# A change to a kernel

A Trainium2 kernel in raw Bass. Each change is traced through the code before it is run; then its result is given, and at the end why.

## The inputs

From the reference program:

~~~python
D_MODEL = 1024
BATCH = 1
SEQ = 512
DEPTH = 2
HEAD_DIM = 64
ROPE_DIMS = HEAD_DIM // 4
ROPE_THETA = 500000.0
Q_BLOCK = 128
CONV_W = 3
CONV_WIDTH = 512
DIFF_HEADS = 4
DIFF_V_DIM = 2 * HEAD_DIM
NSA_HEADS = 8
NSA_GROUPS = 2
NSA_HPG = NSA_HEADS // NSA_GROUPS
CMP_BLOCK = 32
CMP_STRIDE = 16
SEL_BLOCK = 64
SEL_TOPK = 16
N_LOCAL_SEL = 2
WINDOW = 512
PHI_HIDDEN = 128
BRANCH_WIDTH = 512
N_BRANCHES = 3
D_FF = 2816
ALPHA = (2 * DEPTH) ** 0.25
BETA = (8 * DEPTH) ** -0.25
LN_EPS = 1e-5
NEG = -1e30
BIG = 1e30
COL_SIZES = (CONV_WIDTH, CONV_WIDTH, CONV_WIDTH,
             DIFF_HEADS * 2 * HEAD_DIM, DIFF_HEADS * 2 * HEAD_DIM, DIFF_HEADS * DIFF_V_DIM,
             NSA_HEADS * HEAD_DIM, 6 * NSA_GROUPS * HEAD_DIM, N_BRANCHES * NSA_HEADS,
             N_BRANCHES * D_MODEL)
D_IN = sum(COL_SIZES)
SPLIT_POINTS = tuple(int(c) for c in np.cumsum(COL_SIZES)[:-1])
N_MIXERS = 2
N_A_LAYERS = (DEPTH + 1) // 2
N_B_LAYERS = DEPTH // 2
RMS_EPS = 1e-6
def setup_inputs(seed=0):
    out = dict(first_inputs(seed))
    for name, value in second_inputs(seed + 1).items():
        if name != "x":
            out[name + "_2"] = value
    return out
def setup_inputs(seed=0):
    import zlib
    import numpy as np
    out = dict(_drawn_inputs(seed))
    spreads = {}
    factors = {'diff_lambda': 2.957,
     'diff_subln': 6.569,
     'ffn_conv_b': 3.234,
     'a_gate_b_2': 8.0,
     'b_w1_2': 8.0,
     'b_w2_2': 8.0,
     'b_a0_2': 3.055,
     'b_a1_2': 3.023,
     'b_a2_2': 3.154,
     'b_gn_b_2': 8.0,
     'nsa_cmp_pos': 4.416,
     'a_conv_b_2': 3.256,
     'a_b_out_2': 3.48}
    for name, (base, spread) in spreads.items():
        noise = np.random.default_rng([zlib.crc32(name.encode()), seed]).standard_normal(out[name].shape)
        drawn = base * np.exp(spread * noise) if base else spread * noise
        out[name] = __import__('jax').numpy.asarray(drawn.astype(out[name].dtype))
    for name, factor in factors.items():
        out[name] = (out[name] * factor).astype(out[name].dtype)
    return out
~~~

## The kernel

This version passes the check below. Parts that the changes do not touch are left out, as marked.

~~~python
import concourse.bass as bass
from concourse import mybir
from concourse.alu_op_type import AluOpType as ALU
from contextlib import ExitStack
import math
import numpy as np
F32 = mybir.dt.float32
F32R = mybir.dt.float32r
ACT = mybir.ActivationFunctionType
AXX = mybir.AxisListType.X
P = 128
S = 512
D = 1024
KT = D // P
ST = S // P
DEPTH = 2
# ... lines 17 to 22 left out
NCMP = (S - CMP_BLOCK) // CMP_STRIDE + 1
# ... lines 24 to 29 left out
RING = 4
# ... lines 31 to 41 left out
CPL = B_DOWN + C_DOWN
# ... lines 43 to 60 left out
for _name, _n in (("ident", P), ("lane", P), ("maskneg", P), ("mean", P), ("cmask", ST * NCMP),
                  ("cvalid", ST * NCMP), ("cos", S), ("sin", S), ("eps", 1)):
# ... lines 63 to 73 left out
RC = S // P
QU = 4
CH = 64
NC = S // CH
# ... lines 78 to 80 left out
C_LRU_IN, C_LRU_GATE, C_LRU_OUT = 16, 4, 8
C_RKV, C_LORA, C_RWO = 24, 4, 8
C_MQ, C_MK, C_MV, C_MO = 8, 8, 8, 8
HALF = F2T // 2
C_HUP, C_HDN = HALF, 2 * KT
B_MV1 = C_MV // 2 + C_MQ
B_MO = C_MV + C_MQ
B_MFF = B_MO + C_MO
C_TAIL = B_MFF + 2 * (C_HUP + C_HDN)
B_LRU = DEPTH * CPL
B_K0 = B_LRU + C_LRU_IN + C_LRU_GATE
B_LRU_OUT = B_K0 + C_MK
B_TAIL0 = B_LRU_OUT + C_LRU_OUT
B_K1 = B_TAIL0 + C_TAIL
B_RWKV = B_K1 + C_MK
B_LORA = B_RWKV + RING
B_V = B_RWKV + KT + C_LORA
B_R = B_V + KT
# ... lines 99 to 112 stand in the diff
for _name, _n in (("ln", 2 * 6 * KT), ("mem_norm", KT), ("conv_w", 4 * KT), ("conv_b", KT), ("b_in", 2 * KT),
                  ("gate_b", 2 * KT), ("lam", KT), ("b_out", KT), ("mu", 6 * KT), ("w0", KT), ("a0", KT), ("k_k", KT),
                  ("k_a", KT), ("r_k", KT), ("gn_g", KT), ("gn_b", KT), ("rms_eps", 1), ("gn_eps", 1)):
# ... lines 116 to 120 left out
for _name, _n in (("mask1", 2 * CH), ("mask2", 2 * CH), ("upper", SUB), ("lower", SUB), ("reset", S), ("ones", P), ("sel", NHR + 30)):
# ... lines 122 to 152 left out
def build(nc, a, out, stop=None):
    ctx = ExitStack()
    with ctx:
# ... lines 156 to 159 left out
        ps = ctx.enter_context(nc.psum_tensor("ps", [P, 8, 512], F32))
# ... lines 161 to 166 left out
        sb("arena", [P, ARENA, S])
        def over(name, first, n, dt=F32):
            return nc.alloc_sbuf_tensor_at(name, [P, n, S], dt, offset=arena_base + first * S * 4)[:]
        ring, RL = both("ring", [P, RING, CHUNK])
        RHF, RH = both("rounded", [P, RING, CHUNK])
        X, XL = over("X", 0, KT), over("X_lo", 0, KT, F32R)
        AH = over("source_hi", 8, KT, F32R)
        XH, XHF = AH, AH.bitcast(F32)
# ... lines 175 to 182 left out
        def tiles(*parts):
# ... lines 184 to 188 left out
        YH = tiles(over("Y_hi_a", 28, 4, F32R), over("Y_hi", 16, 8, F32R))
        YLs = tiles(over("Y_lo_a", 44, 4, F32R), over("Y_lo_b", 24, 4, F32R), over("Y_lo_c", 36, 4, F32R))
        RS = sb("RS", [P, S])
        G0 = tiles(over("G0_a", 68, 5), over("G0_b", 53, 3))
        GATES = G0 + tiles(over("G1_a", 64, 4), over("G1_b", 32, 4), over("G2_a", 48, 4), over("G2_b", 40, 2), over("G2_c", 52, 1)) + [RS[:]]
        M, ML = G0, tiles(over("M_lo_a", 68, 5, F32R), over("M_lo_b", 53, 3, F32R))
        MR = tiles(over("M_hi", 56, KT, F32R))
# ... lines 196 to 199 left out
        N, NL = over("N", 56, KT), over("N_lo", 56, KT, F32R)
# ... lines 201 to 230 left out
        used = sem("used")
        x_in = [sem(f"x_in{h}") for h in range(4)]
# ... lines 233 to 280 left out
        MIXED = sb("MIXED", [P, KT, S])
# ... lines 282 to 293 left out
        VSGF = VSG[:].rearrange("p t n -> p (t n)")
        CSF = CS[:].rearrange("p t h n -> p (t h n)")
        cos0 = CCOL["cos"][0]
# ... lines 297 to 302 stand in the diff
        TURNING = [t.rearrange("p n s -> p (n s)").rearrange("p (l i c x) -> p l i c x", l=2, i=2, c=NC)
                   for t in (Y[:, 0:KT, :], Z[:, 8:16, :], Z[:, 16:24, :], YL[:, 0:KT, :])]
        def by_pair(t, swapped):
# ... lines 306 to 319 left out
        DIAG = [t.rearrange("p (e n t) -> p e n t", e=2, n=KT)[:, e]
                for t in (VSGF[:, 0:S], VSGF[:, S:2 * S], LEF[:, 0:S], LEF[:, S:2 * S]) for e in range(2)]
# ... lines 322 to 371 left out
        OUT_AT = {i: at for at, i in enumerate((2, 4, 6, 8, 10, 12))}
        FACTOR_AT = {i: at for at, i in enumerate((2, 4, 6, 7, 8, 10, 12))}
        IN_AT = {i: at for at, i in enumerate((0, 3, 5, 9, 11))}
        TOKENS = [slice(h * S // 2, h * S // 2 + S // 2) for h in range(2)]
# ... lines 376 to 386 left out
        lru_in = sem("lru_in")
# ... lines 388 to 397 left out
        src_hi, src_lo = sem("src_hi"), sem("src_lo")
# ... lines 399 to 401 left out
        mix = sem("mix")
# ... lines 403 to 411 left out
            "kp",
            "y", "yc", "center", "sq", "var", "root", "yn", "yt", "out", "hi", "s")}
# ... lines 414 to 419 stand in the diff
            for j in range(RING):
                sp.dma_start(ring[:, j, :], a["weights"][j]).then_inc(landed[j], 16)
                if j == 0:
                    for h in range(KT // 2):
                        two = slice(2 * h, 2 * h + 2)
                        sp.dma_start(X[:, two, :], a["x"][:, two, :]).then_inc(x_in[h], 16)
            sp.dma_start(CST[:], a["cst"]).then_inc(cst_in, 16)
            sp.dma_start(PAR2[:], a["par2"]).then_inc(par2_in, 16)
            def quads(first, end):
                with sp.Fori(first, end) as q:
                    for j in range(RING):
                        sp.wait_ge(used, q * RING + (j + 1 - RING))
                        sp.dma_start(ring[:, j, :], a["weights"][bass.ds(q * RING + j, 1)]
                                     .rearrange("a p c -> (a p) c")).then_inc(landed[j], 16)
            quads(1, B_RWO // RING)
            sp.wait_ge(rw["diag"], 2 * NC * 16)
            sp.wait_ge(rw["back"], 32)
            for c in range(NC):
# ... lines 438 to 443 stand in the diff
                for part in range(4):
                    cols = slice(part * D // 4, part * D // 4 + D // 4)
                    if j or part:
                        sp.wait_ge(rw["back"], 32 + (3 * j + part) * 16)
                    done = landed[j] if part == 3 else rw["back"]
                    sp.dma_start(ring[:, j, cols], a["weights"][B_RWO + j][:, cols]).then_inc(done, 16)
            quads(B_RWO // RING + 1, N_CHUNKS // RING)
            for h in range(2):
                for i, n in enumerate((0, 4)):
                    sp.wait_ge(xr2, 6 * KT + 2 * h + i + 1)
                    sp.dma_start(out[:, n:n + 2, TOKENS[h]], X[:, n:n + 2, TOKENS[h]]).then_inc(out_done, 16)
            sp.wait_ge(out_done, 2 * KT // 2 * 16)
        @block.tensor
        def _(pe):
            mm = nc.tensor.matmul
            def arrived(quad, j):
                pe.wait_ge(landed[j], quad * 16 + 16)
# ... lines 461 to 464 left out
            def warm(bank, n, t=CST):
                for _ in range(n):
                    mm(ps[:, bank, :], cst("mean"), t[:, 0:S], start=True, stop=True)
            def tile(t, k):
                return t[k] if isinstance(t, list) else t[:, k, :]
            def w(j, k):
                return ring[:, j, k * P:k * P + P]
# ... lines 472 to 480 left out
            def high_first(split, bank, hi, lo, rounded, at, ready, base, step=1, banks_free=None, lanes=RING - 1, lag=1):
# ... lines 482 to 501 left out
                for j in range(lanes, RING):
                    if banks_free is not None:
                        pe.wait_ge(banks_free[0], banks_free[1] + (j + 1))
                    product(split + j, j, bank + j, hi, lo)
            def first_quad(split, bank, hi, lo, ready, base, step=1, banks_free=None, lanes=RING - 1, before=None, skewed=False, late=None):
# ... lines 507 to 531 left out
                for j in range(lanes, RING):
                    if banks_free is not None:
                        pe.wait_ge(banks_free[0], banks_free[1] + (j + 1))
                    product(split + j, j, bank + j, hi, lo)
            def product(split, j, bank, hi, lo, between={}):
                for k in range(KT):
                    weights_at(split, j, k)
                    if k in between:
                        between[k]()
                    ins = three(ps[:, bank, :], wh(j, k), wl(j, k), tile(hi, k), tile(lo, k), k == 0, k == KT - 1)
                ins.then_inc(used, 1)
            def tokens(split, j, part, n, bank=0):
                pe.wait_ge(w_lo, split + 1)
                for t in range(ST):
                    for e in range(2):
                        k, c = 2 * part + e, slice(t * P, t * P + P)
                        ins = three(ps[:, bank + t, 0:n], XH[:, k, c], XL[:, k, c], RH[:, j, e * 512:e * 512 + n],
                                    RL[:, j, e * 512:e * 512 + n], k == 0, k == KT - 1)
                ins.then_inc(used, 1)
            def shift(l, i):
                pe.wait_ge((x1pre, x2pre)[i], l * RING + RING + 1)
                mm(ps[:, 4, :], cst("mean"), X[:, 0, :], start=True, stop=True).then_inc(ln["sums"], 1)
# ... lines 554 to 573 left out
            def sums_of(l, i, n):
                at, last = l * 2 + i, n == KT - 1
                pe.wait_ge(ln["xc"], at * KT + n + 1)
                ins = by_block(7, X[:, n, :], False, last)
# ... lines 578 to 642 left out
            for l in range(DEPTH):
# ... lines 644 to 649 left out
                rounded, at = (src_hi, 0) if l == 0 else (ln["hi"], KT)
                high_first(W0, 0, XH, XL, rounded, at, x_ready, l * 16, 2, (zc, l * C_Z), 1 if l == 0 else RING - 1)
                with pe.Fori(1, Z_DQ // RING) as i:
                    for j in range(RING):
                        pe.wait_ge(zc, l * C_Z + i * RING + (j + 1))
                        product(W0 + i * RING + j, j, j, XH, XL)
# ... lines 656 to 771 left out
                for i in range(2):
                    if i == 1:
                        shift(l, 1)
                    for n in range(4):
# ... lines 776 to 780 left out
                        for c in range(3):
                            f = 3 * n + c
                            pe.wait_ge(up_h, l * FT + min(8 * c + 8, FT) + 2)
                            pe.wait_ge(w_lo, W0 + (i * 12 + n_split(B_DOWN) + f + 1))
# ... lines 785 to 865 left out
            def tail(l):
# ... lines 867 to 870 left out
                def values(c):
                    half, j = c // RING, c % RING
                    pe.wait_ge(w_lo, n_split(B + c + half * C_MQ) + 1)
# ... lines 874 to 886 left out
                pe.wait_ge(scaled, 4 + C_LRU_IN + l * KT + KT)
# ... lines 888 to 921 left out
                for c in range(KT):
                    h = c // MT
                    if c >= 4:
                        pe.wait_ge(src_lo, SRC[f"o{l}"] + c - 3)
# ... lines 926 to 933 left out
                for h in range(2):
                    U = B + B_MFF + h * (C_HUP + C_HDN)
                    gemm(U, C_HUP, AH, NL, mup_r, l * F2T + h * HALF, SRC[f"up{l}"] if h == 0 else None, 4, 5 + 6 * l if h == 0 else None, lag=2)
                    def down(i, n):
                        pe.wait_ge(t_ready, i * 4 + (l * 32 + 16 + h * KT + n + 1))
                        for c in range(2):
                            j = (2 * n + c) % RING
                            pe.wait_ge(mup, l * F2T + h * HALF + 8 * c + 8)
                            pe.wait_ge(w_lo, i * 8 + (n_split(U + C_HUP) + 2 * n + c + 1))
# ... lines 943 to 957 left out
                for t in range(2):
                    for c in range(2):
                        j = 2 + c
                        pe.wait_ge(w_lo, n_split(U + C_HUP) + 14 + c + 1)
# ... lines 962 to 972 left out
            gemm(B_LRU, C_LRU_IN, AH, NL, scaled, 0, SRC["lru_in"], 0, 0, third=mem_squares)
            for c in range(C_LRU_GATE):
                half = c // 2
                pe.wait_ge(lru_dve, LRU_CONV + 4 * half + 4)
                arrived((B_LRU + C_LRU_IN + c) // RING, c)
                if c == 0:
                    pe.wait_ge(rms_std, 2)
                if c == 1:
                    pe.wait_ge(scaled, 4 + C_LRU_IN)
# ... lines 982 to 994 left out
            gemm(B_LRU_OUT, C_LRU_OUT, AH, ZL2[:, 16:24, :], t_ready, 0, SRC["lru_out"], skewed=True)
# ... lines 996 to 1011 left out
            def key_tile(n, first=0, end=KT):
                c = key_chunk(n)
                if first == 0:
                    arrived(c // RING, c % RING)
# ... lines 1016 to 1032 left out
            def key_step(k, n):
                pe.wait_ge(mix, k + 1)
                if k == 0:
                    pe.wait_ge(rkv, n + 1)
                    arrived(B_RWKV // RING, n)
# ... lines 1038 to 1053 left out
            arrived(QL, 0)
            for k in range(KT):
                pe.wait_ge(mix, 2 * KT + k + 1)
# ... lines 1057 to 1060 left out
            arrived(QL, 1)
            for k in range(KT):
                pe.wait_ge(mix, 3 * KT + k + 1)
# ... lines 1064 to 1078 left out
            def value_tile(n, first=0, end=KT):
                c = B_V + n
                if first == 0:
                    pe.wait_ge(rkv, 4 + KT if 1 <= n < RING else KT + n + 1)
                    arrived(c // RING, c % RING)
# ... lines 1084 to 1089 left out
            arrived(QL, 2)
# ... lines 1091 to 1102 left out
            pe.wait_ge(mix, 5 * KT)
# ... lines 1104 to 1147 left out
            value_tile(5, 0, 4)
            diagonal_grams(7)
# ... lines 1150 to 1156 stand in the diff
                    pe.wait_ge(rw["bv"], n - 1)
                mm(ps[:, 4 + n % 2, :], cst2("ones"), TMP[n % 2], start=True, stop=True).then_inc(rw["bonus"], 1)
            for n in range(KT):
                c = B_R + n
                if n < RING:
# ... lines 1162 to 1171 stand in the diff
                c, L = u // 2, u % 2
                return LANES[L], QU * L, slice(c * CH, c * CH + CH), c
# ... lines 1174 to 1310 left out
            gemm(B_RWO, C_RWO, AH, OUT_LOW, t_ready, 32, SRC["rwo"], before=(QU, last_turned), skewed=True,
# ... lines 1312 to 1315 left out
        def _(act):
            av = nc.scalar.activation
            def round_chunk(quad, j):
                act.wait_ge(landed[j], quad * 16 + 16)
                av(RH[:, j, FRONT], ring[:, j, FRONT], ACT.Copy).then_inc(w_hi_half, 1)
                av(RH[:, j, BACK], ring[:, j, BACK], ACT.Copy).then_inc(w_hi, 1)
            def ahead(quad, j, end=None):
                if end is None or quad * RING + j + 3 < end:
                    round_chunk(quad + (j + 3) // RING, (j + 3) % RING)
            def last_slot(quad):
                round_chunk(quad, RING - 1)
            def unit_slot(j):
                act.wait_ge(rw["back"], 32 + (3 * j + 3) * 16)
                round_chunk(B_RWO // RING, j)
            def round_run(quad, before):
                act.wait_ge(used, before)
                for j in range(RING - 1):
                    round_chunk(quad, j)
            def squared(l, i, n):
# ... lines 1335 to 1340 left out
                av(SQ[n % 2], X[:, n, :], ACT.Square).then_inc(ln["act"], 1)
            def layer_norm(l, i, bias, following):
# ... lines 1343 to 1349 left out
                if at == 2 * DEPTH - 1:
                    act.wait_ge(par2_in, 16)
                    for n in range(KT):
                        act.wait_ge(s["y"], at * KT + n + 1)
                        av(X[:, n, :], X[:, n, :], ACT.Identity, bias=par(bias, n, 1)).then_inc(xr2, 1)
                        if n >= 1:
                            av(SQX[:, n - 1, :], X[:, n - 1, :], ACT.Square).then_inc(rms_sq, 1)
                        act.wait_ge(xr2, n + 1)
                        av(AH[:, n, :], X[:, n, :], ACT.Copy, scale=par2("ln", n, 1)).then_inc(src_hi, 1)
                    av(SQX[:, KT - 1, :], X[:, KT - 1, :], ACT.Square).then_inc(rms_sq, 1)
                else:
                    for n in range(KT):
                        act.wait_ge(s["y"], at * KT + n + 1)
                        av(XH[:, n, :], X[:, n, :], ACT.Identity, bias=par(bias, n, 1)).then_inc(s["hi"], 1)
# ... lines 1364 to 1371 left out
            for j in range(RING - 1):
                round_chunk(0, j)
                if j == 0:
                    for n in range(KT):
                        if n % 2 == 0:
                            act.wait_ge(x_in[n // 2], 16)
                        av(XH[:, n, :], X[:, n, :], ACT.Copy).then_inc(src_hi, 1)
# ... lines 1379 to 1562 left out
            def split_in(residual, gain, first=0, end=KT + 1, slot_at=None):
                for n in range(first, end):
                    if slot_at is not None and n == slot_at[1]:
                        last_slot(slot_at[0])
                    if n < KT:
                        act.wait_ge(xr2, residual * KT + n + 1)
                        av(AH[:, n, :], X[:, n, :], ACT.Copy, scale=gain[:, n:n + 1]).then_inc(src_hi, 1)
                    if n >= 1:
                        av(SQX[:, n - 1, :], X[:, n - 1, :], ACT.Square).then_inc(rms_sq, 1)
# ... lines 1572 to 1577 left out
            def out_tiles(first, i, gain, bank=0, bias=None):
                for n in range(KT):
# ... lines 1580 to 1583 left out
                    if bias is None:
                        squared(i, n, o)
                        av(N[:, n, :], o, ACT.Copy, scale=gain[:, n:n + 1]).then_inc(t_ready, 1)
                    else:
                        squared(i, n, o, bias=par2(bias, n, 1))
                        av(N[:, n, :], o, ACT.Identity, scale=gain[:, n:n + 1], bias=GB[:, n:n + 1]).then_inc(t_ready, 1)
# ... lines 1590 to 1593 left out
            def copies(first, tiles, dst, at, done, func=ACT.Copy, cols=S, bias=None, bank=0, split=True, end=None):
# ... lines 1595 to 1601 left out
                with act.Fori(0, tiles // RING - (end is not None)) as i:
                    quad(i)
                if end is not None:
                    quad(tiles // RING - 1)
            def rounded(hi, src, ready, base):
                for n in range(KT):
                    act.wait_ge(ready, base + n + 1)
                    av(hi[:, n, :], src[:, n, :], ACT.Copy).then_inc(src_hi, 1)
            def tail(l):
# ... lines 1611 to 1661 left out
                for c in range(KT):
                    act.wait_ge(m_o, l * KT + c + 1)
                    av(AH[:, c, :], ps[:, c % 4, :], ACT.Copy).then_inc(src_hi, 1)
# ... lines 1665 to 1667 left out
                for h in range(2):
                    U = B + B_MFF + h * (C_HUP + C_HDN)
                    def up_squares(i, *tiles):
                        for j in tiles:
# ... lines 1672 to 1690 left out
                    for c in range(C_HDN - (2 if l == 1 and h == 1 else 0)):
                        act.wait_ge(used, U + C_HUP + c + 1)
                        ahead((U + C_HUP + c) // RING, c % RING, B + C_TAIL)
                        if c % 2:
# ... lines 1695 to 1697 left out
                            else:
# ... lines 1699 to 1701 left out
                                squared(6 + 6 * l, n, N[:, n, :])
                                av(N[:, n, :], N[:, n, :], ACT.Copy, scale=gain(l, 5)[:, n:n + 1])
# ... lines 1704 to 1708 left out
                for t in range(2):
                    act.wait_ge(t_ready, 4 + 32 + 24 + KT - 1 + t + 1)
                    av(SQ2[(KT - 1) % 2][:, TOKENS[t]], N[:, KT - 1, TOKENS[t]], ACT.Square).then_inc(rms_sq, 1)
                    av(N[:, KT - 1, TOKENS[t]], N[:, KT - 1, TOKENS[t]], ACT.Copy, scale=gain(l, 5)[:, KT - 1:KT])
# ... lines 1713 to 1715 left out
                for t in range(2):
                    for i, n in enumerate((6, 2)):
                        act.wait_ge(in_add, len(IN_AT) + 2 * t + i + 1)
                        act.dma_start(out[:, n:n + 2, TOKENS[t]], X[:, n:n + 2, TOKENS[t]]).then_inc(out_done, 16)
            act.dma_start(MN, a["mem"]).then_inc(mem_in, 16)
            def lru_tiles(*tiles):
                for n in tiles:
                    act.wait_ge(scaled, 4 + n + 1)
                    av(Z[:, n, :], Z[:, n, :], ACT.Gelu_apprx_tanh if n < KT else ACT.Identity, bias=par2("b_in", n, 1)).then_inc(lru_in, 1)
            for c in range(C_LRU_IN):
                if c == RING + 1:
                    root(0, 7)
                act.wait_ge(used, B_LRU + c + 1)
                if c:
                    ahead((B_LRU + c) // RING, c % RING, B_LRU + C_LRU_IN)
# ... lines 1731 to 1752 left out
            def lru_gates(c):
                act.wait_ge(used, B_LRU + C_LRU_IN + c + 1)
# ... lines 1755 to 1758 left out
            def lru_out_high(*tiles):
                for n in tiles:
                    act.wait_ge(lru_dve, KT + 8 * (n // 4) + 4 + n % 4 + 1)
                    av(AH[:, n, :], Z[:, 16 + n, :], ACT.Copy).then_inc(src_hi, 1)
            LRU_OUT_QUAD = B_LRU_OUT // RING
            for half in range(2):
                tiles = range(4 * half, 4 * half + 4)
# ... lines 1766 to 1768 left out
                for n in tiles:
# ... lines 1770 to 1773 left out
                for n in tiles:
                    av(N[:, n, :], Y[:, n, :], ACT.Exp, scale=LRU[:, 1, n:n + 1]).then_inc(lru_ea, 1)
# ... lines 1776 to 1778 left out
                for n in tiles:
                    act.wait_ge(lru_dve, KT + 8 * half + n % 4 + 1)
                    av(Z[:, 8 + n, :], Z[:, 8 + n, :], ACT.Sqrt).then_inc(lru_m, 1)
            round_chunk(LRU_OUT_QUAD, 0)
            lru_out_high(4, 5)
            round_chunk(LRU_OUT_QUAD, 1)
            lru_out_high(6, 7)
            round_chunk(LRU_OUT_QUAD, 2)
            last_slot(LRU_OUT_QUAD)
            out_tiles(B_LRU_OUT, 2, gain(0, 1), bias="b_out")
            tail(0)
            act.dma_start(CST2[:, 0:NCST2], a["cst2"]).then_inc(cst2_in, 16)
            for n in range(KT):
                act.wait_ge(xr2, 3 * KT + n + 1)
                av(SQX[:, n, :], X[:, n, :], ACT.Square).then_inc(rms_sq, 1)
# ... lines 1794 to 1799 stand in the diff
                av(KH[n], by_chunk(o), ACT.Copy)
                av(AR[:, 1, n, :], o, ACT.Copy, scale=par2("k_k", n, 1))
                if n == 0:
                    act.wait_ge(keys_moved, 16)
                if n == RING:
                    act.wait_ge(kk["sum"], 1)
                av(KSQ[:, n % RING, :], o, ACT.Square, scale=par2("k_k", n, 1)).then_inc(rkv, 1)
            for n in range(RING):
                key_copied(n)
# ... lines 1809 to 1816 left out
            for n in range(KT):
# ... lines 1818 to 1820 left out
                    act.wait_ge(rw["lora_a"], n + 1)
                else:
                    act.wait_ge(used, B_LORA + 3)
# ... lines 1824 to 1831 stand in the diff
            def exps(n):
                act.wait_ge(cum, n + 1)
                av(MID[:, 0, n, :], MID[:, 0, n, :], ACT.Exp, scale=K0)
# ... lines 1835 to 1880 left out
            diagonal(5)
            diagonal(6)
            values(4)
# ... lines 1884 to 1891 stand in the diff
                              SOLVE[:, i].rearrange("p s t -> p (s t)")).then_inc(rw["back"], 16)
            def diagonals():
                act.wait_ge(rw["back"], 16)
                for c in range(NC):
                    for h in range(2):
                        act.dma_start(DIAG[c][h * HD:h * HD + HD, 0:QU, :],
                                      D2[0, c // 2, :, h, c % 2 * CH:c % 2 * CH + CH].rearrange("n p t -> p n t")).then_inc(rw["diag"], 16)
            def bias(n):
# ... lines 1900 to 1907 stand in the diff
            def unit(u):
                c, L = u // 2, u % 2
# ... lines 1910 to 1944 left out
            def output_high(u):
# ... lines 1946 to 1950 left out
                else:
                    ins.then_inc(src_hi, QU)
# ... lines 1953 to 1985 left out
            out_tiles(B_RWO, 8, gain(1, 1))
            tail(1)
        @block.vector
        def _(dve):
            v = nc.vector
            tt, ts, stt = v.tensor_tensor, v.tensor_scalar, v.scalar_tensor_tensor
            def remainder(lo, whole, hi, done, each=1):
                tt(lo, whole, hi, ALU.subtract).then_inc(done, each)
# ... lines 1994 to 1996 left out
            def layer_norm(l, i, gain, bias, done, each):
                s, at = ln, l * 2 + i
                def less(*tiles):
                    for n in tiles:
                        tt(X[:, n, :], X[:, n, :], ps[:, 4, :], ALU.subtract)
                def low(n):
                    if at == 2 * DEPTH - 1:
                        dve.wait_ge(src_hi, HI0 + SRC["lru_in"] + n + 1)
                        stt(NL[:, n, :], X[:, n, :], par2("ln", n, 1), XHF[:, n, :], ALU.mult, ALU.subtract).then_inc(src_lo, 1)
                    else:
                        dve.wait_ge(s["hi"], at * KT + n + 1)
                        stt(XL[:, n, :], X[:, n, :], par(bias, n, 1), XHF[:, n, :], ALU.add, ALU.subtract).then_inc(done, each)
# ... lines 2009 to 2020 left out
                for t in range(KT + 2):
# ... lines 2022 to 2024 left out
                    if t < KT:
                        stt(X[:, t, :], X[:, t, :], par(gain, t, 1), ps[:, 6, :], ALU.mult, ALU.mult).then_inc(s["y"], 1)
                    if t + 2 < KT:
                        less(t + 2)
            def whole_residual(l, i, ready, each, done):
                s, at = ln, l * 2 + i
                xl = XL.bitcast(F32)
                sum_x, sum_q, SHIFT = [ps[:, b, :] for b in (5, 6, 7)]
                for n in range(RING):
                    product = ps[:, n, :]
                    dve.wait_ge(used, ready + each * (n + 1))
                    stt(product, xl[:, n, :], ALPHA, product, ALU.mult, ALU.add)
                    dve.drain()
                    stt(X[:, n, :], XHF[:, n, :], ALPHA, product, ALU.mult, ALU.add).then_inc(done, 1)
# ... lines 2039 to 2041 left out
                for n in range(RING):
                    tt(X[:, n, :], X[:, n, :], SHIFT, ALU.subtract).then_inc(s["xc"], 1)
# ... lines 2044 to 2046 left out
                def shifted_low(n):
                    stt(X[:, n, :], xl[:, n, :], ALPHA, SHIFT, ALU.mult, ALU.subtract)
                dve.drain()
                tt(sum_x, X[:, 0, :], X[:, 1, :], ALU.add)
# ... lines 2051 to 2053 left out
                for n in (2, 3):
                    dve.drain()
                    tt(sum_x, sum_x, X[:, n, :], ALU.add)
                    squares(n)
                for n in range(RING, KT):
                    product, high = ps[:, n - RING, :], XHF[:, n, :]
                    last = n == KT - 1
                    if last:
                        dve.drain()
                        stt(X[:, n, :], high, ALPHA, X[:, n, :], ALU.mult, ALU.add)
                    dve.wait_ge(used, ready + each * (n + 1))
                    if not last:
                        stt(product, high, ALPHA, product, ALU.mult, ALU.add)
                    dve.drain()
                    tt(X[:, n, :], X[:, n, :], product, ALU.add).then_inc(s["xc"], 1)
                    if n < KT - 2:
                        dve.drain()
                        ins = tt(RS[:] if n == KT - 3 else sum_x, sum_x, X[:, n, :], ALU.add)
# ... lines 2072 to 2118 left out
            for n in range(KT):
                dve.wait_ge(src_hi, n + 1)
# ... lines 2121 to 2320 left out
            def low_of(gain, base):
                def part(n):
                    dve.wait_ge(src_hi, HI0 + base + n + 1)
                    stt(NL[:, n, :], X[:, n, :], gain[:, n:n + 1], XHF[:, n, :], ALU.mult, ALU.subtract).then_inc(src_lo, 1)
# ... lines 2325 to 2350 left out
            def residual(i, lo=None):
# ... lines 2352 to 2357 left out
                for t in range(KT + 1):
# ... lines 2359 to 2363 left out
                    if t < KT:
                        dve.drain()
                        tt(X[:, t, :], X[:, t, :], scaled_n, ALU.add).then_inc(xr2, 1)
# ... lines 2367 to 2373 left out
            def end_residual(h, between=None):
# ... lines 2375 to 2382 left out
                scaled_to(N[:, 6:8, t], 6).then_inc(out_add, 1)
                scaled_to(END_SCRATCH[0], 0)
                scaled_to(N[:, 2:4, t], 2).then_inc(out_add, 1)
# ... lines 2386 to 2399 left out
            def remainders(lo, whole, base, first=0, end=KT):
                for n in range(first, end):
                    dve.wait_ge(src_hi, HI0 + base + n + 1)
                    remainder(lo[:, n, :], whole[:, n, :], XHF[:, n, :], src_lo)
            def gain(l, i):
                return par2("ln", (l * 6 + i) * KT, KT)
            def tail(l):
                B = B_TAIL0 if l == 0 else B_TAIL1
                residual(2 + 6 * l, low_of(gain(l, 2), SRC[f"q{l}"]))
# ... lines 2409 to 2428 left out
                for c in range(KT):
                    dve.wait_ge(src_hi, HI0 + SRC[f"o{l}"] + c + 1)
                    remainder(YL[:, c, :], ps[:, c % 4, :], XHF[:, c, :], src_lo)
                squares(4 + 6 * l)
                residual_ahead(4 + 6 * l, low_of(gain(l, 4), SRC[f"up{l}"]))
                last = n_split(B + B_MFF) + RING - 1
# ... lines 2435 to 2439 left out
                for h in range(2):
                    U = B + B_MFF + h * (C_HUP + C_HDN)
                    def up(i, bank):
                        for j in range(RING):
# ... lines 2444 to 2447 left out
                            remainder(HL[:, t, :], HW[:, t, :], HRF[:, t, :], mup)
# ... lines 2449 to 2454 left out
                for n in range(KT if l == 0 else KT - 1):
                    dve.wait_ge(used, B + C_TAIL - C_HDN + 2 * n + 2)
                    tt(N[:, n, :], PART[:, n, :], ps[:, n % 4, :], ALU.add).then_inc(t_ready, 1)
                    if n >= 2:
                        add_square(6 + 6 * l, n - 1)
                if l == 0:
                    residual(6)
                    return
                add_square(12, KT - 2)
                def last_sum(h):
                    dve.wait_ge(used, N_CHUNKS - 2 + h + 1)
                    tt(N[:, KT - 1, TOKENS[h]], PART[:, KT - 1, TOKENS[h]], ps[:, END_BANK[h], TOKENS[h]], ALU.add).then_inc(t_ready, 1)
# ... lines 2467 to 2474 left out
            def lru_scaled(*tiles):
                for n in tiles:
                    dve.wait_ge(used, B_LRU + n + 1)
                    tt(Z[:, n, :], ps[:, n if n < KT else n % RING, :], RS[:], ALU.mult).then_inc(scaled, 1)
            def mem_low(l):
                dve.wait_ge(mem_hi, KT + l + 1)
                remainder(MNL, MN, MNHF, mem_lo)
# ... lines 2482 to 2521 left out
            for n0 in (0, 4):
                dve.wait_ge(lru_in, KT + n0 + 4)
                for n in range(n0, n0 + 4):
                    ts(Z[:, 16 + n, :], Z[:, 8 + n, :], par2("conv_w", 3 * KT + n, 1), par2("conv_b", n, 1), ALU.mult, ALU.add)
                for k in (2, 1, 0):
# ... lines 2527 to 2529 left out
                    for n in range(n0, n0 + 4):
                        y = Z[:, 16 + n, 3 - k:S]
                        ins = stt(y, Z[:, 8 + n, 0:S - 3 + k], par2("conv_w", k * KT + n, 1), y, ALU.mult, ALU.add)
# ... lines 2533 to 2537 left out
            def lru_low(n0):
                remainders(ZL2[:, 16:24, :], Z[:, 16:24, :], SRC["lru_out"], n0, n0 + 2)
            for half in range(2):
                tiles = range(4 * half, 4 * half + 4)
                for n in tiles:
# ... lines 2543 to 2546 left out
                for n in tiles:
                    dve.wait_ge(lru_ea, 12 * half + 4 + 2 * (n % 4) + 1)
                    stt(Z[:, 8 + n, :], N[:, n, :], 1.0, Z[:, 8 + n, :], ALU.add, ALU.mult).then_inc(lru_dve, 1)
# ... lines 2550 to 2574 left out
            def mixed(dst, mu, n):
                stt(dst[:, n, :], Y[:, n, :], par2("mu", mu * KT + n, 1), N[:, n, :], ALU.mult, ALU.add).then_inc(mix, 1)
# ... lines 2577 to 2584 left out
            for n0 in range(0, KT, 2):
                for n in (n0, n0 + 1):
                    stt(N[:, n, :], X[:, n, :], gain(1, 0)[:, n:n + 1], RS[:], ALU.mult, ALU.mult)
                dve.drain()
                for n in (n0, n0 + 1):
                    tt(Y[:, n, 1:S], N[:, n, 0:S - 1], N[:, n, 1:S], ALU.subtract)
                    ts(Y[:, n, 0:1], N[:, n, 0:1], -1.0, None, ALU.mult)
# ... lines 2592 to 2601 left out
            for n in range(KT):
                mixed(MIX_R, 0, n)
            dve.wait_ge(cst2_in, 16)
            def decay(n):
# ... lines 2606 to 2610 left out
                v.tensor_copy(MID[:, 0:2, n, :], t4[:, :, CH // 2 - 1].unsqueeze(1).to_broadcast([P, 2, NC]))
                tt(MID[:, 2, n, :], t4[:, :, CH - 1], t4[:, :, CH // 2 - 1], ALU.subtract)
                tt(T[:, n, :].rearrange("p (c t) -> p c t", c=NC), t4, t4[:, :, CH // 2 - 1:CH // 2].to_broadcast([P, NC, CH]),
# ... lines 2614 to 2619 stand in the diff
            v.reciprocal(ROWS, ROWS).then_inc(kk["root"], 1)
            for n in range(KT):
                k, a, b = KH[n], AR[:, 1, n, :], BH[n]
# ... lines 2623 to 2635 left out
            def r_hat(n):
                dve.wait_ge(used, B_R + n + 1)
                tt(AR[:, 0, n, :], ps[:, (B_R + n) % 4, :], T[:, n, :], ALU.mult).then_inc(rw["r"], 1)
# ... lines 2639 to 2714 left out
            def output_low(u):
# ... lines 2716 to 2718 left out
                else:
                    dve.wait_ge(src_hi, HI0 + SRC["rwo"] + n0 + QU)
                ins = tt(out_of(3, u % 2, c), out_of(0, u % 2, c), four_heads(XHF[:, n0:n0 + QU, t]), ALU.subtract)
                if c == NC - 1:
                    ins.then_inc(src_lo, QU)
# ... lines 2724 to 2738 left out
            for u in range(RU):
# ... lines 2740 to 2760 left out
                if U_WO < u < U_WO + RING:
                    j = u - U_WO - 1
                    dve.wait_ge(w_hi, n_split(B_RWO) + j + 1)
# ... lines 2764 to 2767 left out
            variance(RU - 1)
            normed(RU - 1)
# ... lines 2770 to 2775 stand in the diff
        def _(pool):
            def remainder(split, j):
                pool.wait_ge(w_hi_half, split + 1)
                nc.gpsimd.tensor_tensor(RL[:, j, FRONT], ring[:, j, FRONT], RH[:, j, FRONT].bitcast(F32), ALU.subtract).then_inc(w_lo_half, 1)
                pool.wait_ge(w_hi, split + 1)
                nc.gpsimd.tensor_tensor(RL[:, j, BACK], ring[:, j, BACK], RH[:, j, BACK].bitcast(F32), ALU.subtract).then_inc(w_lo, 1)
            def remainders(split, quads):
                with pool.Fori(0, quads) as i:
                    for j in range(RING):
                        remainder(split + i * RING + j, j)
            for l in range(DEPTH):
                W0 = l * SPL
                if l == 0:
                    remainder(0, 0)
                    pool.wait_ge(w_lo, RING - 1)
                    remainder(RING - 1, RING - 1)
# ... lines 2792 to 2794 left out
                remainder(W0 + n_split(B_DV0), B_DV0 % RING)
                for c in range(B_DV, B_MERGE):
                    remainder(W0 + n_split(c), c % RING)
                remainders(W0 + n_split(B_MERGE), (CPL - B_MERGE) // RING)
            def but_last_slot(first, end, quad):
                remainders(n_split(first), (quad - first) // RING)
                for j in range(RING - 1):
                    remainder(n_split(quad) + j, j)
                pool.wait_ge(w_lo, n_split(quad) + RING)
                remainders(n_split(quad) + RING, (end - quad) // RING - 1)
            first, n = SPLIT_RUNS[0]
            remainders(n_split(first), n // RING)
            first, n = SPLIT_RUNS[1]
            but_last_slot(first, first + n, B_TAIL0 + B_MFF)
            for n in range(KT):
# ... lines 2810 to 2815 stand in the diff
            for u in range(RU):
                B, c, n0 = LANES[u % 2], u // 2, QU * (u % 2)
# ... lines 2818 to 2832 left out
                    pool.wait_ge(rw["ut"], u - 1)
                for b in range(P // SUB):
                    rows, at = slice(b * SUB, b * SUB + SUB), b % 2 * SUB
# ... lines 2836 to 2842 stand in the diff
                for i, n in enumerate((6, 2)):
                    pool.wait_ge(out_add, OUT_AT[12] * (KT - 2) + KT - 2 + 2 * h + i + 1)
                    x = X[:, n:n + 2, TOKENS[h]]
                    nc.gpsimd.tensor_tensor(x, x, N[:, n:n + 2, TOKENS[h]], ALU.add).then_inc(in_add, 1)
# ... lines 2847 to 2904 left out
        first, second = rows(kv[:, D:])
# ... lines 2906 to 2928 left out
def second_constants():
# ... lines 2930 to 2933 left out
    part = {
        "mask1": np.concatenate([r % CH <= t, np.ones((P, CH))], axis=1), "mask2": np.concatenate([r % CH <= t, r % CH < t], axis=1),
        "upper": r % SUB < b, "lower": r % SUB >= b, "reset": np.tile((np.arange(S) % CH != 0)[None], (P, 1)),
# ... lines 2937 to 2940 left out
def constants():
    f = np.float32
    pos = np.arange(S, dtype=f)
    inv = (np.float32(500000.0) ** (-np.arange(0, 16, 2, dtype=f) / f(16))).astype(f)
    ang = (pos[:, None] * inv[None, :]).astype(f)
    cos, sin = np.ones((P, S), f), np.zeros((P, S), f)
# ... lines 2947 to 2951 left out
    t = np.arange(S).reshape(ST, P).T[:, :, None]
# ... lines 2953 to 2960 left out
def kernel(**inputs):
# ... lines 2962 to 2965 left out
    arrays = {
        "x": i["x"][0].T.reshape(KT, P, S).transpose(1, 0, 2),
# ... lines 2968 to 2973 left out
    aps = {k: nc.dram_tensor(f"in_{k}", v.shape, F32, kind="ExternalInput").ap() for k, v in arrays.items()}
    out = nc.dram_tensor("out_x", (P, KT, S), F32, kind="ExternalOutput").ap()
    build(nc, aps, out)
    r = run_bass_kernel_spmd(nc, [{f"in_{k}": v for k, v in arrays.items()}], core_ids=[0])
    return np.ascontiguousarray(r.results[0]["out_x"].transpose(1, 0, 2).reshape(D, S).T)[None]
~~~

## The check

Each version is built for the chip and then run in the instruction-level simulator with its race detector on. The run must end, and the outputs must be finite and agree with the reference within bounds. A version can fail by a data race, a semaphore race, a deadlock, NaN or inf, wrong values, a read of memory that it has not written, or a refusal by the build. The simulator fills memory that was never written with NaN and refuses most reads of bytes that still belong to an earlier tile.

## Change 1, to the kernel above

~~~diff
--- before.py
+++ after.py
@@ -99,14 +99,14 @@
 B_RWO = B_R + KT
 B_TAIL1 = B_RWO + C_RWO
 N_CHUNKS = B_TAIL1 + C_TAIL
-SPLIT_RUNS = ((B_LRU, C_LRU_IN), (B_LRU_OUT, C_LRU_OUT + C_TAIL), (B_RWO, C_RWO + C_TAIL))
+SPLIT_RUNS = ((B_LRU, C_LRU_IN), (B_LRU_OUT, C_LRU_OUT + C_TAIL), (B_R, KT), (B_RWO, C_RWO + C_TAIL))
 SPL = CPL - C_PHI
 def n_split(c):
     if c < CPL:
         return c if c <= B_PHI else c - C_PHI
     return DEPTH * SPL + sum(min(max(c - b, 0), n) for b, n in SPLIT_RUNS)
 HI0 = KT
-SRC = {n: KT * i for i, n in enumerate(("lru_in", "lru_out", "q0", "o0", "up0", "rwo", "q1", "o1", "up1"))}
+SRC = {n: KT * i for i, n in enumerate(("lru_in", "lru_out", "q0", "o0", "up0", "rec", "rwo", "q1", "o1", "up1"))}
 NHR = D // HD
 P2COL = {}
 _at = 0
@@ -297,6 +297,7 @@
         MIX_K, MIX_W, MIX_A = SPARE, MIXED, T
         MIX_G, MIX_V, MIX_R = Z[:, 16:24, :], MIXED, N
         BONUS = MIXED
+        REC_HI, REC_LO = XL, NL
         KSQ, GROWTH = Z[:, 24:28, :], Z[:, 26:28, :]
         TW, TA_, TG = Y[0:HD, 8, :], Y[HD:P, 8, :], Y[:, 10, :]
         AR = over("AR", 8, 2 * KT).rearrange("p (a n) s -> p a n s", a=2)
@@ -414,6 +415,8 @@
         D1 = nc.dram_tensor("diag_in", (2, RC, 2, QU // 2, 2, P, SUB), F32).ap()
         D2 = nc.dram_tensor("diag_out", (2, RC, KT // 2, 2, P, SUB), F32).ap()
         D3 = nc.dram_tensor("mem_keys", (P, KT, S2), F32).ap()
+        D4 = nc.dram_tensor("residual", (P, KT, S), F32).ap()
+        x_saved, x_back = x_in[1], x_in[2]
         block = ctx.enter_context(nc.Block())
         @block.sync
         def _(sp):
@@ -438,6 +441,8 @@
                 for h in range(2):
                     sp.dma_start(DIAG[c][h * HD:h * HD + HD, QU:2 * QU, :],
                                  D2[1, c // 2, :, h, c % 2 * CH:c % 2 * CH + CH].rearrange("n p t -> p n t")).then_inc(rw["diag"], 16)
+            sp.wait_ge(used, B_R + KT)
+            sp.dma_start(X, D4).then_inc(x_back, 16)
             sp.wait_ge(rw["tok"], 6)
             for j in range(RING):
                 sp.wait_ge(used, B_RWO - RING + j + 1)
@@ -1150,7 +1155,8 @@
             value_tile(5, 4)
             value_tile(6)
             value_tile(7)
-            pe.wait_ge(mix, 6 * KT)
+            pe.wait_ge(src_hi, HI0 + SRC["rec"] + KT)
+            pe.wait_ge(src_lo, SRC["rec"] + KT)
             def bonus(n):
                 pe.wait_ge(rw["prod"], n + 1)
                 if n >= 2:
@@ -1162,10 +1168,7 @@
                     pe.wait_ge(rkv, 2 * KT + n + 1)
                 else:
                     pe.wait_ge(rw["r"], n - RING + 1)
-                arrived(c // RING, c % RING)
-                for k in range(KT):
-                    ins = mm(ps[:, c % 4, :], w(c % RING, k), MIX_R[:, k, :], start=(k == 0), stop=(k == KT - 1))
-                ins.then_inc(used, 1)
+                product(n_split(c), c % RING, c % 4, REC_HI, REC_LO)
                 if n >= 2:
                     bonus(n - 2)
             def unit(u):
@@ -1794,6 +1797,8 @@
             root(7, 0, P)
             act.wait_ge(mq, 8)
             act.dma_start(D3, KEYS1).then_inc(keys_moved, 16)
+            act.wait_ge(mix, KT)
+            act.dma_start(D4, X).then_inc(x_saved, 16)
             def key_copied(n):
                 act.wait_ge(used, B_RWKV + n + (C_LORA if n >= RING else 0) + 1)
                 o = ps[:, (0, 1, 2, 3, 0, 3, 1, 2)[n], :]
@@ -1824,8 +1829,17 @@
                 av(VH[n], by_chunk(ps[:, 4 + n % 3, :]), ACT.Sigmoid, bias=par2("a0", n, 1)).then_inc(la, 1)
                 if n == 4:
                     av(G2W, ring[:, 3, :], ACT.Copy).then_inc(rw["g2"], 1)
-            for n in range(RING, KT):
-                key_copied(n)
+            def rec_high(*tiles):
+                for n in tiles:
+                    act.wait_ge(mix, 5 * KT + n + 1)
+                    av(REC_HI[:, n, :], N[:, n, :], ACT.Copy).then_inc(src_hi, 1)
+            act.wait_ge(x_saved, 32)
+            key_copied(4)
+            rec_high(0, 1, 2, 3)
+            key_copied(5)
+            rec_high(4, 5, 6, 7)
+            key_copied(6)
+            key_copied(7)
             act.wait_ge(kk["sum"], 2)
             av(ROWS, ps[:, 7, 0:P], ACT.Sqrt).then_inc(kk["root"], 1)
             av(JUNK[:], par2("rms_eps"), ACT.Exp)
@@ -1884,8 +1898,12 @@
             diagonal(7)
             act.wait_ge(rw["in"], RC * 16)
             solve_in(1)
+            REC_QUAD = B_R // RING
+            round_chunk(REC_QUAD, 0)
             for n in range(5, KT):
                 values(n)
+                round_chunk(REC_QUAD, n - 4)
+            round_chunk(REC_QUAD + 1, 0)
             def solved(i):
                 act.wait_ge(rw["solved"], i + 1)
                 act.dma_start(D2[i].rearrange("c n h (b s) t -> (c n h b) (s t)", b=P // SUB),
@@ -1900,8 +1918,11 @@
                 act.wait_ge(rw["bv"], n + 1)
                 av(BONUS[:, n, :], BONUS[:, n, :], ACT.Identity, bias=par2("gn_b", n, 1)).then_inc(rw["bias"], 1)
             solved(0)
+            round_chunk(REC_QUAD + 1, 1)
             diagonals()
+            round_chunk(REC_QUAD + 1, 2)
             av(JUNK[:], par2("rms_eps"), ACT.Sqrt)
+            round_chunk(REC_QUAD + 1, 3)
             for n in range(4):
                 bias(n)
             solved(1)
@@ -2614,6 +2635,9 @@
                    ALU.subtract).then_inc(cum, 1)
             for n in range(KT):
                 decay(n)
+            for n in range(KT):
+                dve.wait_ge(src_hi, HI0 + SRC["rec"] + n + 1)
+                remainder(REC_LO[:, n, :], N[:, n, :], X[:, n, :], src_lo)
             dve.wait_ge(kk["root"], 1)
             ts(ROWS, ROWS, 1e-12, None, ALU.max)
             dve.drain()
@@ -2770,6 +2794,7 @@
             gated(RU - 1)
             output_low(RU - 1)
             mem_low(1)
+            dve.wait_ge(x_back, 32)
             squares(8)
             tail(1)
         @block.gpsimd
@@ -2810,6 +2835,8 @@
                 pool.wait_ge(rw["ext"], n + 1)
                 d = STAGE[:, n % 2].rearrange("p c h t -> p (c h) t")
                 nc.gpsimd.tensor_tensor(d, d, cst2("upper").unsqueeze(1).to_broadcast([P, 2 * RC, SUB]), ALU.mult).then_inc(rw["cut"], 1)
+            for c in range(B_R, B_R + KT):
+                remainder(n_split(c), c % RING)
             pool.wait_ge(rw["hat"], KT)
             for L in range(2):
                 nc.gpsimd.memset(LANES[L]["sh"], 0.0)
@@ -2836,7 +2863,7 @@
                     ins = nc.gpsimd.tensor_copy(B["xt"][rows, :, at:at + SUB], B["xd"][rows])
                 ins.then_inc(rw["xtd"], 1)
                 pool.wait_ge(rw["xtd"], u + 1)
-            first, n = SPLIT_RUNS[2]
+            first, n = SPLIT_RUNS[3]
             remainder(n_split(first) + RING - 1, RING - 1)
             but_last_slot(first + RING, first + n, B_TAIL1 + B_MFF)
             for h in range(2):
~~~

### Trace

1. The hunks, in order.
- `SPLIT_RUNS` gains `(B_R, KT)`: 8 more split chunks on `w_hi`, `w_hi_half`, `w_lo`.
- `SRC` gains "rec" at 40; "rwo" moves from 40 to 48, later names by 8.
- `REC_HI, REC_LO = XL, NL`: float32r views of X (arena tiles 0-7) and N (tiles 56-63).
- DRAM tensor `D4`; `x_saved, x_back = x_in[1], x_in[2]`.
- SP: after `used >= B_R + KT`, DMA `D4` to X, 16 on `x_back`.
- PE: the `mix` wait is replaced by `src_hi` and `src_lo` waits.
- PE: `arrived` and plain matmuls are replaced by `product` on banks `c % 4`.
- ACT: after `mix >= KT`, DMA X to `D4`, 16 on `x_saved`.
- ACT: wait `x_saved >= 32`; `rec_high` copies N into X among `key_copied(4..7)`.
- ACT: eight `round_chunk` calls, writing RH.
- DVE: eight remainders in place in N.
- DVE: `x_back >= 32` before `squares(8)`.
- Pool: eight `remainder` calls writing RL; run index 2 becomes 3.

2. Chunk numbers. `B_V = B_RWKV + KT + C_LORA`, `B_R = B_V + 8`, `B_RWO = B_R + 8`. `quads(1, B_RWO // RING)` ends on `B_RWO`, so `B_R` is a multiple of 4: n = 0..7 use slots 0,1,2,3,0,1,2,3. ACT rounds (Q,0), then `n - 4` = 1,2,3, then (Q+1, 0..3): eight chunks in order. `n_split` places them between the second run and `B_RWO`, and `SPLIT_RUNS[3]` is again the `B_RWO` run. The counts agree.

3. `src_hi` and `src_lo`. With `HI0 = 8`, `src_hi` stands at 48 after "up0"; `rec_high` takes it to 49..56. DVE waits 49 at n = 0 and 56 at n = 7; PE waits 56 and `src_lo >= 48`, reached by eight remainders from 40. "rwo" starts from 48 through the dictionary. This closes.

4. `x_in[1]` and `x_in[2]`. Each got 16 from the first load, waited at 16 by ACT in `act.wait_ge(x_in[n // 2], 16)`. ACT issues the save itself, later. The SP restore follows `used >= B_R + 8`, downstream of that ACT wait. A value of 32 means both DMAs are complete; no other increments are printed.

5. Save of X. Are all writers of X finished? `mix >= KT` follows the DVE loop reading `X[:, n, :]` into N, and ACT earlier waited `xr2 >= 3 * KT + n + 1`. The save and the squares only read. `act.wait_ge(x_saved, 32)` precedes the first overwrite. The DVE reads of X precede `mixed(MIX_R, 0, n)` on the in-order DVE queue, and `rec_high` waits `mix >= 41..48`. Write after read is closed by that wait.

6. Values. REC_HI is N rounded; REC_LO is `N - X`, read through the float32 view of the same bytes, written over N at the same addresses. `low` with `XL` from `X` has this form. Other readers of N between are in lines left out. PE previously read `MIX_R` as late as these matmuls, so the lifetime of N is unchanged.

7. A cycle through `rec_high`? ACT needs `mix >= 48`. The printed DVE order is all `mixed`, then `cst2_in`, then `decay`; the waits at 2592-2601 are left out. DVE's new wait on `src_hi` sits after `decay(7)` and before `kk["root"]`, which ACT raises after `rec_high`. ACT needs `key_copied(4)`, `(5)` first: `used >= B_RWKV + 9`, `+ 10`. The PE order of those key tiles is left out; `decay` precedes the new DVE wait, so `cum` is not withheld. No cycle is visible here.

8. RH and RL slot reuse, ACT side. For n = 0..3, the previous user of RH is `MIX_K`, which the key tiles read before the value tiles; value tiles use `arrived` and the raw ring. `round_chunk(Q+1, j)` waits `landed[j]` for chunk `B_R + 4 + j`, whose DMA waits `used >= B_R + j + 1`, the end of product j. So RH slot j is overwritten only after product j, which itself needed `w_lo` from Pool's read of it. Pool's RL write follows `w_hi_half`. This is ordered.

9. A cycle through the early rounding? `round_chunk(Q, 0)` needs chunk `B_R`, loaded after `used >= B_V + 5`: `value_tile(4)` done, and ACT has just run `values(4)`. (Q,1..3) follow `values(5..7)` likewise. `round_chunk(Q+1, 0)` needs product 0: `rkv >= 17` and Pool's remainder 0. `values(n)` presumably raises `rkv` to 16 after eight calls; the constant `2 * KT + n + 1` would then be unreachable, so the count is resolved from the passing code: `value_tile` waits up to `KT + 7 + 1 = 16` before value 7 is copied, so `rkv` carries an offset, ending at 20 or more, and 17..20 come from `values(4..7)`. All precede (Q+1,0).

10. Pool placement. The eight remainders stand after the `cut` loop and before `rw["hat"]`. Remainder 4 needs (Q+1,0); remainder 5 needs (Q+1,1), which ACT issues after `solved(0)`, waiting `rw["solved"] >= 1`. Who raises it? The printed Pool code has no such increment; its unit loop begins after `hat`. The producer is left out. Remainder 6 needs `diagonals()`, waiting `back >= 16` from `solved(0)`'s DMA. Products 4..7 wait `rw["r"]`, from `r_hat(n)`, and DVE's interleaving of `r_hat` with the solve is left out. Of the products, (Q+1,3) needs only product 3. `bias(0..3)` and `solved(1)` now come after it. No cycle follows from printed lines.

11. SP placement. The new `used >= B_R + 8` wait follows the SP `DIAG` loads, which need `back >= 32`, that is `solved(1)`. ACT reaches `solved(1)` after all roundings, and product 7 needs nothing from SP beyond `quads`. The next SP wait on `used` reaches the same value at j = 3.

12. Restore of X. Write after read: PE's last read ends at `used >= B_R + 8`; DVE's remainders precede PE's `src_lo` wait. `D4` was complete at `x_saved >= 32`, upstream through `src_hi`. DVE waits `x_back >= 32` before `tail(1)`; ACT's reads of X follow `xr2`. Pool adds into X under `in_add` follow `out_add` from DVE. Is X scratch during the units? It held the residual there before, so it cannot be.

13. RH, RL, ring in the unit phase. SP overwrites `ring[:, j]` in parts after `used >= B_RWO - 4 + j + 1`, product 4+j, downstream of ACT's and Pool's reads. `unit_slot` rounding follows those parts. Whether `G2W`, `LANES` or `STAGE` alias RH or RL is in lines left out; `G2W` is written from `ring[:, 3, :]` as a copy, and its definition is not printed.

14. Weighing. Counts, semaphores and X's round trip close on printed lines. The riskiest new access is the restore DMA into X, closed by `sp.wait_ge(used, B_R + KT)` and `dve.wait_ge(x_back, 32)`. Open points are the `solved` producer and possible aliases of RH or RL, both unprinted. The forecast is a pass.

Verdict before the run: it passes the check (chance of passing: 62 in 100).

### Result

The version read memory that it had not written, or went out of bounds.

~~~text
RuntimeError: Attempt to read data for sbuf tensor X_51 (id: 11) accessed memory that's potentially conflicting with
  - X_lo_52 (line 169, 
~~~

## Trying a fix

The message says that a read through X_51 meets bytes that belong to X_lo_52, and it gives line 169, the allocation inside `over`; the rest is cut. `X` and `XL` are two tensors over arena tiles 0 to 7. The change makes `rec_high` write `REC_HI`, which is `XL`, so those bytes become X_lo's. DVE's `remainder(REC_LO[:, n, :], N[:, n, :], X[:, n, :], src_lo)` then reads them under the name X. Step 6 called this a view of the same bytes, but it is a separate tensor. The kernel's own form is `XL.bitcast(F32)`, as in `whole_residual`. The subtraction must read the high part by that form. The save reads X before `rec_high`, and the restore writes X before its next reads, so both may keep their name. `REC_LO` is read by PE under its own name.

~~~diff
--- before.py
+++ after.py
@@ -2638,5 +2638,5 @@
             for n in range(KT):
                 dve.wait_ge(src_hi, HI0 + SRC["rec"] + n + 1)
-                remainder(REC_LO[:, n, :], N[:, n, :], X[:, n, :], src_lo)
+                remainder(REC_LO[:, n, :], N[:, n, :], REC_HI.bitcast(F32)[:, n, :], src_lo)
             dve.wait_ge(kk["root"], 1)
             ts(ROWS, ROWS, 1e-12, None, ALU.max)
~~~

The remainder now reads the bytes through the tensor that wrote them, with the same address, order and values, and no count changes. The restore DMA gives the bytes back to X before `squares(8)`. What remains is what the first fault may hide: the second quad of roundings, of which `(REC_QUAD + 1, 1)` stands behind `solved(0)`, against left-out DVE lines with `r_hat` and the solve, and aliases in lines left out. A pass is more likely than not. Chance of passing: 77 in 100.

The patched version passed the check.

The run confirms the renamed operand: the patched version passes, so none of the faults that the forecast feared behind the first shows in the check (not run on a chip). The patch only quiets the check. `REC_HI.bitcast(F32)[:, n, :]` names the same addresses with the same dtype, in the same order, so the program computes what it did before. It gives up no overlap and no part of the change.

## Why change 1 failed

The rule comes from the message and the stated check: the simulator refuses most reads through one tensor of bytes last written through another.

The passing kernel has the same overlay and was protected by its names. There `low` reads X last written as X, and `whole_residual` reads what `low` wrote through `xl = XL.bitcast(F32)`.

The code settles that only the checker objects: the bytes are the intended ones, and the `src_hi` wait orders the read after the write (not run on a chip).

The trace in hindsight. Step 6 visited the line and closed it wrongly: "read through the float32 view of the same bytes". It assumed that X is a view of `XL`, as step 1 did with "float32r views of X". The step checked addresses and never asked under which name the bytes were last written.

Its support, "`low` with `XL` from `X` has this form", does not cover the operand at fault. In `low` the high part is read through `XHF`, a bitcast of the tensor that ACT wrote. That line and `xl = XL.bitcast(F32)` showed the needed form before the run.

Step 14 therefore ranked the restore DMA as the riskiest access and missed this read. The semaphore counts of steps 2 and 3 recount correctly. The patched version keeps the restore and every count, and passes.

To carry over. When a change writes through one of two tensors whose SBUF bytes overlap, check the name under which each later read reaches those bytes. For the simulator most reads must go through the tensor that last wrote the bytes, or a bitcast of it, until the other tensor is written again.
